# A change to a kernel

A Trainium2 kernel in raw Bass. Each change is traced through the code before it is run; then its result is given, and at the end why.

## The inputs

From the reference program:

~~~python
D_MODEL = 1024
BATCH = 1
SEQ = 256
DEPTH = 1
FOX_HEADS = 8
FOX_HEAD_DIM = 128
FOX_WIDTH = FOX_HEADS * FOX_HEAD_DIM
FOX_BLOCK = 128
GDN_HEADS = 8
GDN_HEAD_K = 128
GDN_HEAD_V = 128
GDN_K_WIDTH = GDN_HEADS * GDN_HEAD_K
GDN_V_WIDTH = GDN_HEADS * GDN_HEAD_V
GDN_CONV = 4
GDN_CONV_CH = 2 * GDN_K_WIDTH + GDN_V_WIDTH
GDN_CHUNK = 64
D_FF = 2816
FFN_CONV = 3
EPS = 1e-6
IN_SIZES = (FOX_WIDTH, FOX_WIDTH, FOX_WIDTH, FOX_HEADS,
            GDN_K_WIDTH, GDN_K_WIDTH, GDN_V_WIDTH, GDN_HEADS, GDN_HEADS, GDN_V_WIDTH,
            D_MODEL, D_MODEL)
D_IN = sum(IN_SIZES)
GRID_W = 64
NA_WIDTH = D_MODEL // 2
NA_HEADS = 8
NA_HEAD_DIM = NA_WIDTH // NA_HEADS
WIN_ROWS_MAX = 8
WIN_COLS = 16
POOL_WIDTH = D_MODEL - NA_WIDTH
POOL_WINDOWS = (2, 4, 8, 16)
POOL_GROUPS = len(POOL_WINDOWS)
POOL_GROUP_DIM = POOL_WIDTH // POOL_GROUPS
MIX_WIDTH = NA_WIDTH + POOL_WIDTH
IN_WIDTH = 3 * NA_WIDTH + POOL_WIDTH
D_FF_2 = -(-8 * D_MODEL // (3 * 256)) * 256
def setup_inputs(seed=0):
    out = dict(first_inputs(seed))
    for name, value in second_inputs(seed + 1).items():
        if name != "x":
            out[name + "_2"] = value
    return out
def setup_inputs(seed=0):
    import zlib
    import numpy as np
    out = dict(_drawn_inputs(seed))
    spreads = {}
    factors = {'gdn_norm': 2.929,
     'norm1_g_2': 4.546,
     'q_norm_g_2': 8.0,
     'k_norm_g_2': 8.0,
     'rpb_2': 19.992,
     'pool_scale_2': 5.232,
     'norm2_g_2': 12.524}
    for name, (base, spread) in spreads.items():
        noise = np.random.default_rng([zlib.crc32(name.encode()), seed]).standard_normal(out[name].shape)
        drawn = base * np.exp(spread * noise) if base else spread * noise
        out[name] = __import__('jax').numpy.asarray(drawn.astype(out[name].dtype))
    for name, factor in factors.items():
        out[name] = (out[name] * factor).astype(out[name].dtype)
    return out
~~~

## The kernel

This version passes the check below. Parts that the changes do not touch are left out, as marked.

~~~python
from contextlib import ExitStack
import numpy as np
import concourse.bass as bass
from concourse import mybir
F32 = mybir.dt.float32
F32R = mybir.dt.float32r
ALU = mybir.AluOpType
ACT = mybir.ActivationFunctionType
AX = mybir.AxisListType
P = 128
T = 256
TT = T // P
D = 1024
KD = D // P
HEADS = 8
DH = 128
UNITS = HEADS * TT
FF = 2816
KF = FF // P
# ... lines 20 to 26 stand in the diff
GRID_ROWS = T // GRID
WIN_COLS = 16
RPB_ROWS, RPB_COLS = 15, 31
NA_DIM = 64
NA_W = HEADS * NA_DIM
POOL_WINDOWS = (2, 4, 8, 16)
POOL_REACH = max(POOL_WINDOWS) // 2
BLOCK = 16
NBLK = P // BLOCK
SIZES = (D, D, D, HEADS, D, D, D, HEADS, HEADS, D, D, D)
C_FQ, C_FK, C_FV, C_FF, C_GQ, C_GK, C_GV, C_GA, C_GB, C_GZ, C_GF, C_GG = (sum(SIZES[:i]) for i in range(12))
# ... lines 38 to 42 left out
for _name, _n in (("norm_mix", KD), ("norm_ffn", KD), ("norm1", KD), ("norm2", KD), ("norm_final", KD), ("gconv", 24 * 4),
                  ("fconv", 2 * KF * 3), ("gdn_norm", 1), ("pool_scale", 4), ("qg", 1), ("kg", 1),
# ... lines 45 to 50 left out
for _name, _n in (("ident", P), ("upper", P), ("ones", 4), ("causal", P), ("decay_mask", P),
# ... lines 52 to 59 left out
DOWN_ORDER = [(k, c) for k in range(0, KF - 6, HALF) for c in range(2)] + [(k, c) for c in range(2) for k in (16, 20)]
def panels():
    out = []
    def add(product, x, fm, w, k0, kt, c0):
        out.append((product, x, "fm" if fm else "tm", w, k0, kt, c0, PW))
    def add_wide(product, x, w, k0, kt, c0, apart=PW):
        out.append((product, x, "wide", w, k0, kt, c0, apart))
    for k in (0, HALF):
        for j in range(2):
            add(("k", j), "mix", True, "w_in", k, HALF, C_GK + j * PW)
    for i, (kind, j) in enumerate(CONV_ORDER):
        c0 = {"k": C_GK, "q": C_GQ, "v": C_GV, "z": C_GZ}[kind]
        if kind == "z":
            add_wide((kind, j), "mix", "w_in", HALF * CONV_ORDER[:i].count((kind, j)), HALF, c0 + j * WIDE)
        else:
            add((kind, j), "mix", True, "w_in", 0, KD, c0 + j * PW)
    for j in range(2):
        for k in (0, HALF):
            add_wide(("fv", j), "mix", "w_in", k, HALF, C_FV + j * WIDE)
    for j in range(4):
        for kind, c0 in (("fq", C_FQ), ("fk", C_FK)):
            add((kind, j), "mix", True, "w_in", 0, KD, c0 + j * PW)
    for kind, x, w, c0 in (("gate_f", "mix", "w_in", C_GF), ("gate_g", "mix", "w_in", C_GG),
                           ("branch_f", "yf", "w_branch_fox", 0), ("branch_g", "yg", "w_branch_gdn", 0)):
        for j in range(4):
            add((kind, j), x, True, w, 0, KD, c0 + j * PW)
    for c in range(2):
        for k in (0, HALF):
            add_wide(("out", c), "y", "w_out", k, HALF, c * WIDE)
    for k in (0, HALF):
        for s in range(2):
            add(("up", s, 0), "ffn", True, "w_up", k, HALF, s * FF)
    for j in range(1, KF // 2):
        for s in range(2):
            add(("up", s, j), "ffn", True, "w_up", 0, KD, s * FF + j * PW)
    for k, c in DOWN_ORDER:
        add_wide(("down", c), "act", "w_down", k, min(HALF, KF - k), c * WIDE)
    for kind, j, c in (("qk2", 0, 0), ("qk2", 1, 1), ("u2", 0, 6), ("v2", 0, 4)):
        for k in (0, HALF):
            add_wide((kind, j), "norm1", "w_in_2", k, HALF, c * PW, 2 * PW if kind == "qk2" else PW)
    for k in (4, 0):
        for c in range(2):
            add_wide(("out2", c), "pooled" if k else "na", "w_out_2", k, HALF, c * WIDE)
    for k in (0, HALF):
        for s, w in enumerate(("w_gate_2", "w_up_2")):
            out.append((("up2", s, 0), "norm2", "hl", w, k, HALF, 0, PW))
    for j in range(1, KF // 2):
        for s, w in enumerate(("w_gate_2", "w_up_2")):
            out.append((("up2", s, j), "norm2", "hl", w, 0, KD, j * PW, PW))
    for k, c in DOWN_ORDER:
        add_wide(("down2", c), "act2", "w_down_2", k, min(HALF, KF - k), c * WIDE)
    return out
PLAN = panels()
HALVES = [(i, k, min(n, p[5] - k)) for i, p in enumerate(PLAN) for n in (2 if p[2] == "wide" else HALF,)
          for k in range(0, p[5], n)]
LANDED = [16 * sum(1 + (PLAN[j][7] != PW) for j in range(i % 3, i + 1, 3) if j != 3) for i in range(len(PLAN))]
# ... lines 116 to 151 left out
def build(nc, a, out, scratch_a, scratch_x, scratch_c):
    ctx = ExitStack()
    with ctx:
        def sem(name):
            return ctx.enter_context(nc.semaphore(name))
# ... lines 157 to 160 left out
        xhi, xlo = x_halves[:, 0], x_halves[:, 1]
        raw = [at(f"panel_raw{i}", [P, KD * PW], 3 + i) for i in range(3)]
        whi = [at(f"panel_hi{i}", [P, HALF * PW], 6 + i / 2, F32R) for i in range(4)]
        wlo = [at(f"panel_lo{i}", [P, HALF * PW], 8 + i / 2, F32R) for i in range(4)]
# ... lines 165 to 232 left out
        st = small("stats", [P, 176])
# ... lines 234 to 249 left out
        def PR(name):
            lo, hi = PARAMS[name]
            return prm[:, lo:hi]
        ident, upper, ones = C("ident"), C("upper"), C("ones")[:, 0:1].broadcast_to([P, P])
        minus_half = st[:, 127:128]
        x_sums = st[:, 0:4].rearrange("p (m c) -> p m c", m=2)
        row_sums = st[:, 0:8].rearrange("p (s m c) -> p s m c", s=2, m=2)
        rsq, half_rsq = st[:, 120:124], st[:, 124:126]
# ... lines 258 to 267 left out
        beta_u = st[:, 16:32]
        gc_u = st[:, 32:48]
        egc_u = st[:, 48:64]
        kdec_s = st[:, 64:72]
        s_u, inv_rk = st[:, 72:88], st[:, 160:176]
        ss_k, ss_q = st[:, 88:104], st[:, 104:120]
        nst = st[:, 48:48 + 32].rearrange("p (h c) -> p h c", c=4)
        def col2(i):
            return slice(i * PW, (i + 1) * PW)
        def wide(i):
            return slice(i * WIDE, (i + 1) * WIDE)
        def four_units(b):
            return slice(4 * b, 4 * b + 4)
        def fox_stats(hh):
            return st[:, 128 + 4 * hh:130 + 4 * hh], st[:, 130 + 4 * hh:132 + 4 * hh]
# ... lines 283 to 301 left out
        def qk_sums(j):
            return st[:, 16 * (1 + j):16 * (2 + j)]
        def fconv(s, j, c, back):
            w = PARAMS["fconv"][0] + (s * KF + 2 * j + c) * 3 + 2 - back
            return prm[:, w:w + 1]
        def gconv(p, c, back):
            w = PARAMS["gconv"][0] + (8 * KINDS[p[0]] + 2 * p[1] + c) * 4 + 3 - back
            return prm[:, w:w + 1]
        TOK = {"k": tok_k, "v": tok_v}
        def conv_rows(c):
            kind, j = CONVS[c]
            return (kT if kind == "k" else qT)[:, four_units(j), :].rearrange("p (f t) d -> p f (t d)", t=2)
        s_x = [[sem(f"x_landed{m}_{c}") for c in range(2)] for m in range(TT)]
# ... lines 315 to 320 stand in the diff
        s_minus_half, s_zeros = sem("minus_half_set"), sem("zeros_set")
        s_sq_act, s_sq_dve = sem("row_squares_by_act"), sem("row_squares_by_dve")
        s_gained = [sem(f"gained_h{c}") for c in range(2)]
        s_msum, s_mean, s_rms, s_rms2 = sem("square_sums"), sem("square_means"), sem("row_rms"), sem("row_rms_products")
        s_prm = sem("params_scaled")
        s_h_act, s_h_dve = sem("h_scaled_by_act"), sem("h_scaled_by_dve")
        s_xhi = sem("x_hi_turned")
# ... lines 328 to 367 left out
        rings = {"few": [0, 1], "fox": [2, 3], "side": [4, 5, 6, 7], "gemm": [0, 1, 2, 3]}
# ... lines 369 to 375 left out
        def bank_of(key):
            return banks[place[key][0]]
        def room(key):
            n, use = place[key]
            return [(s_emptied[n], use)] if use else []
        def filled(key):
            return s_filled[place[key][0]], fill[key]
        def empties(key):
            return s_emptied[place[key][0]]
        def emptied(key):
            n, use = place[key]
            return s_emptied[n], use + 1
        def will_fill(key):
            n = place[key][0]
            times[n] += 1
            fill[key] = times[n]
            return s_filled[n]
# ... lines 393 to 400 left out
        def side(key):
            return bank_for("side", key)
# ... lines 403 to 406 left out
        weights = {"w_in": a["w_in"][0], "w_branch_fox": a["w_branch_fox"][0], "w_branch_gdn": a["w_branch_gdn"][0],
# ... lines 408 to 410 left out
        def w_rows(w, k0, kt, c0, n):
            return w[k0 * P:(k0 + kt) * P, c0:c0 + n].rearrange("(k p) c -> p k c", p=P)
        def panel_view(flat, how, k0, kt):
            n = WIDE if how == "wide" else PW
            return flat[:, k0 * n:(k0 + kt) * n].rearrange("p (k c) -> p k c", c=n)
        def raw_view(i, k0, kt):
            return panel_view(raw[i % 3], PLAN[i][2], k0 + (HALF if i == 3 else 0), kt)
        def raw_landed(i):
            return (s_raw_4th, 16) if i == 3 else (s_raw[i % 3], LANDED[i])
# ... lines 420 to 422 left out
        X_OF = {"mix": (xhi, xlo), "ffn": (xhi, xlo), "norm1": (xhi, xlo), "norm2": (xhi, xlo), "yf": (yfh, yfl),
                "yg": (ygh, ygl), "y": (yh, yl), "act": (acth, actl), "act2": (acth, actl), "na": (mixh, mixl),
                "pooled": (mixh, mixl)}
        def x_ready(x, kx):
            j = kx // 2
            if x in ("mix", "ffn", "norm1", "norm2"):
# ... lines 429 to 445 left out
        def tensor_program(e):
            def mm(o, l, r, start=True, stop=True):
                return e.matmul(o, l, r, start=start, stop=stop, skip_group_check=True)
            waited = set()
            def gemm(n):
                i, k0, kt = HALVES[n - 1]
                key, x, how, _, kp, _, _, _ = PLAN[i]
                first, last = n - 1 == FIRST_HALF[key], n == END[key]
                two = how in ("wide", "hl")
                targets = [(*key, 0), (*key, 1)] if two else [key]
                if first:
                    for target in targets:
# ... lines 458 to 474 stand in the diff
                            mm(o, hi[:, k, js], x_halves[:, :, kx, :], begin and k == 0, False)
                            i_ = mm(o[:, 0:T], lo[:, k, js], xh[:, kx, :], False, last and k == kt - 1)
                            continue
                        for m, (xx, ww) in enumerate(((xh, hi), (xl, hi), (xh, lo))):
                            l, r = (ww[:, k, js], xx[:, kx, :]) if how == "fm" else (xx[:, kx, js], ww[:, k, :])
                            i_ = mm(o, l, r, begin and k == 0 and m == 0, last and k == kt - 1 and m == 2)
                    if two and last and j == 0:
                        i_.then_inc(will_fill(targets[0]), 1)
                i_.then_inc(s_half, 1)
            def turn_x(x, j):
                key = ("turn", x, j)
                b3 = pairs(side(key))
                for s, v in room(key):
                    e.wait_ge(s, v)
                for k in range(2):
# ... lines 490 to 495 stand in the diff
                bank = side(key)
                for s, v in room(key):
                    e.wait_ge(s, v)
                e.wait_ge(s_rms, order)
                for m in range(TT):
                    i_ = e.transpose(bank[:, m * P:(m + 1) * P], rsq[:, m:m + 1].broadcast_to([P, P]), ident)
                i_.then_inc(will_fill(key), 1)
            def conv_turn(c):
                key = ("conv_turn", c)
                b4 = units(side(key))
                src = conv_rows(c) if CONVS[c][0] == "k" else conv_tmp[SEQ.index(CONVS[c]) % 4]
                for s, v in room(key):
                    e.wait_ge(s, v)
                e.wait_ge(s_gated, c + 1)
                for f in range(2):
                    for t in range(TT):
                        i_ = e.transpose(b4[:, 2 * f + t, :], src[:, f, t * P:(t + 1) * P], ident)
                i_.then_inc(will_fill(key), 1)
            def q_sums(c):
                key = ("q_sums", c)
                bank = side(key)
                for s, v in room(key):
# ... lines 518 to 526 left out
                i_.then_inc(will_fill(key), 1)
            def gates_pe(stage):
                key = ("gates", stage)
                bank = side(key)
                for s, v in room(key):
                    e.wait_ge(s, v)
                if stage == 0:
                    e.wait_ge(s_sm_lo, 1)
                    for k in range(KD):
                        for m, (xx, ww) in enumerate(((xhi, wsmh), (xlo, wsmh), (xhi, wsml))):
                            i_ = mm(bank[0:SMALL, 0:T], ww[:, k, :], xx[:, k, :], k == 0 and m == 0,
                                    k == KD - 1 and m == 2)
                if stage == 1:
                    e.wait_ge(*emptied(("gates", 0)))
                    for m in range(TT):
                        i_ = e.transpose(bank[:, m * SMALL:(m + 1) * SMALL], gateT[:, m * P:(m + 1) * P],
                                         ident[0:SMALL, 0:SMALL])
# ... lines 544 to 550 left out
                if stage == 3:
                    for b0, c0 in ((0, 0), (256, 8)):
                        mm(bank[0:8, b0:b0 + 128], lg0[:, c0:c0 + 8], upper)
                        if c0 == 0:
                            mm(bank[0:8, b0 + 128:b0 + 256], lg0[:, 0:8], ones, True, False)
                        i_ = mm(bank[0:8, b0 + 128:b0 + 256], lg1[:, c0:c0 + 8], upper, c0 != 0, True)
                i_.then_inc(will_fill(key), 1)
            def turn_units(name, src, b):
                key = (name, b)
                b4 = units(side(key))
                for s, v in room(key):
                    e.wait_ge(s, v)
                for u in range(4):
                    i_ = e.transpose(b4[:, u, :], src[:, 4 * b + u, :], ident)
                i_.then_inc(will_fill(key), 1)
            def products_kk(name, rhs, b):
                key = (name, b)
                b4 = units(side(key))
                for s, v in room(key):
# ... lines 570 to 572 left out
                i_.then_inc(will_fill(key), 1)
            def px_16(b):
                key = ("px", 0, b)
                bank = of_16(side(key))
                for s, v in room(key):
# ... lines 578 to 583 left out
                i_.then_inc(will_fill(key), 1)
            def xp_16(b):
# ... lines 586 to 594 left out
                i_.then_inc(will_fill(key), 1)
            def x_turn(b):
# ... lines 597 to 605 left out
                i_.then_inc(will_fill(key), 1)
            def px_32(b):
# ... lines 608 to 616 left out
                i_.then_inc(will_fill(key), 1)
            def xp_32(b):
# ... lines 619 to 627 left out
                i_.then_inc(will_fill(key), 1)
            def px_64(b):
# ... lines 630 to 637 left out
                i_.then_inc(will_fill(key), 1)
            def xp_64(b):
# ... lines 640 to 647 left out
                i_.then_inc(will_fill(key), 1)
            def x_turn2(b):
# ... lines 650 to 656 left out
                i_.then_inc(will_fill(key), 1)
            def four(name, b, terms):
# ... lines 659 to 666 left out
                i_.then_inc(will_fill(key), 1)
# ... lines 668 to 698 left out
            def fox_scores(hh):
# ... lines 700 to 706 left out
                mm(bank[:, P:3 * P], qfT[:, hh, P:T], kfT[:, hh, :]).then_inc(will_fill(key), 1)
            def fox_turn(hh):
# ... lines 709 to 713 left out
                for u in range(3):
                    i_ = e.transpose(bank[:, u * P:(u + 1) * P], fox_p[hh % 3][:, u * P:(u + 1) * P], ident)
                i_.then_inc(will_fill(key), 1)
            def fox_values(hh):
                key = ("fox_y", hh)
                bank = bank_for("fox", key)
                for s, v in room(key):
# ... lines 721 to 727 left out
                mm(bank[:, P:T], vf[:, 1, vs], pT[:, 2 * P:3 * P], False, True).then_inc(will_fill(key), 1)
            def qk_turn(j, s_):
                key = ("qk_turn", j, s_)
                b3 = pairs(side(key))
                for s, v in room(key):
                    e.wait_ge(s, v)
                e.wait_ge(s_n_tok, j + 1)
                for f in range(2):
                    for m in range(TT):
                        i_ = e.transpose(b3[:, f, m * P:(m + 1) * P], qk2[:, j, m, s_, f * P:(f + 1) * P], ident)
                i_.then_inc(will_fill(key), 1)
            def na_scores(pair):
                heads = (2 * pair, 2 * pair + 1)
                for hh in heads:
                    side(("na_s", hh))
                    for s, v in room(("na_s", hh)):
# ... lines 744 to 746 left out
                for m in range(TT):
                    for p0, hh in zip((0, NA_DIM), heads):
                        i_ = mm(pairs(bank_of(("na_s", hh)))[:, m, :],
                                q2T[p0:p0 + NA_DIM, pair, m * P:(m + 1) * P], k2T[p0:p0 + NA_DIM, pair, :])
                        if m == TT - 1:
                            i_.then_inc(will_fill(("na_s", hh)), 1)
            def na_turn(hh):
                key = ("na_t", hh)
                c3 = pairs(side(key))
                for s, v in room(key):
                    e.wait_ge(s, v)
                e.wait_ge(s_na_norm, hh + 1)
                for k in range(2):
                    for m in range(TT):
                        i_ = e.transpose(c3[:, k, m * P:(m + 1) * P], na_p[hh % 4][:, m, k * P:(k + 1) * P], ident)
                i_.then_inc(will_fill(key), 1)
            def na_values(pair):
                key = ("na_y", pair)
                bank = side(key)
                for s, v in room(key):
# ... lines 767 to 771 left out
                for k in range(2):
                    for p0, hh in ((0, 2 * pair), (NA_DIM, 2 * pair + 1)):
                        i_ = mm(bank[p0:p0 + NA_DIM, 0:T], v2[:, k, hh * NA_DIM:(hh + 1) * NA_DIM],
                                na_pT[hh % 4][:, k, :], k == 0, k == 1)
                i_.then_inc(will_fill(key), 1)
            def pool_mean(g):
                key = ("pool_m", g)
                bank = side(key)
                for s, v in room(key):
# ... lines 781 to 787 left out
                i_.then_inc(will_fill(key), 1)
            def pool_out(g):
                key = ("pool_y", g)
                bank = side(key)
                for s, v in room(key):
                    e.wait_ge(s, v)
                e.wait_ge(*emptied(("pool_m", g)))
                e.wait_ge(s_wpool, 16)
                mm(bank[:, 0:T], wpool[:, g, :], poolT[:, g, :]).then_inc(will_fill(key), 1)
            e.wait_ge(s_zeros, 1)
            for _ in range(WARM_UP):
                mm(banks[0], zeros[:, 0:P], zeros)
# ... lines 800 to 806 stand in the diff
                    for j in range(2, 4):
                        e.wait_ge(s_h_act, j - 1)
                        e.wait_ge(s_h_dve, j + 3)
                        turn_x("mix", j)
                if n in (15, 17, 25, 27):
                    gates_pe((15, 17, 25, 27).index(n))
                if n - 6 in CONV_AT and CONVS[CONV_AT[n - 6]][0] == "q":
# ... lines 814 to 858 left out
                for x, kind in (("ffn", "out"), ("norm1", "down"), ("norm2", "out2")):
                    for c in range(2):
                        if n == END[kind, c] + 1:
                            for m in range(TT):
                                e.wait_ge(*emptied((kind, c, m)))
                            for j in (2 * c, 2 * c + 1):
                                turn_x(x, j)
                if n == END["out", 1] + 3:
                    row_factor("ffn", 2)
                if n == END["out2", 1] + 3:
                    row_factor("norm2", 5)
# ... lines 870 to 883 left out
        def scalar_program(e):
            def copy(o, i_, scale=1.0):
                return e.activation(o, i_, ACT.Copy, scale=scale)
            def split(n):
                if n > STEPS:
                    return
                i, k0, kt = HALVES[n - 1]
                e.wait_ge(*raw_landed(i))
                if n > 4:
                    e.wait_ge(s_half, n - 4)
                how = PLAN[i][2]
                copy(panel_view(whi[(n - 1) % 4], how, 0, kt), raw_view(i, k0, kt)).then_inc(s_hi, 1)
# ... lines 896 to 900 left out
            def turn_x(x, j, gain):
                b3 = pairs(bank_of(("turn", x, j)))
                e.wait_ge(*filled(("turn", x, j)))
                for k in range(2):
                    f = 2 * j + k
                    i_ = copy(xhi[:, f, :], b3[:, k, :], gain[:, f:f + 1])
                i_.then_inc(s_xhi, 1)
            def row_factor(x):
                e.wait_ge(*filled(("row", x)))
                copy(norm_row, bank_of(("row", x))[:, 0:T]).then_inc(empties(("row", x)), 1)
# ... lines 911 to 933 left out
            def conv_out(c):
# ... lines 935 to 937 left out
                if kind == "k":
                    copy(tok_k[:, four_units(j), :], bank).then_inc(empties(("conv_turn", c)), 1)
# ... lines 940 to 967 left out
            def scaled_keys(dst, tile, scales, heads, s_done):
                for hh in heads:
                    copy(dst[:, hh, :], tok_k[:, 2 * hh + tile, :], scales[hh]).then_inc(s_done, 1)
# ... lines 971 to 977 left out
            def turned(name, dst, b):
                e.wait_ge(*filled((name, b)))
                copy(dst[:, four_units(b), :], units(bank_of((name, b)))).then_inc(empties((name, b)), 1)
            def px_16():
                e.wait_ge(*filled(("px", 0, 1)))
                copy(of_pairs(PX[0], 0)[:, units_8(1)], of_16(bank_of(("px", 0, 1)))).then_inc(empties(("px", 0, 1)), 1)
# ... lines 984 to 1000 left out
            def four(name, b, dst, scale=1.0):
                e.wait_ge(*filled((name, b)))
                copy(dst, units(bank_of((name, b))), scale).then_inc(empties((name, b)), 1)
# ... lines 1004 to 1016 left out
            def fox_turned(hh):
# ... lines 1018 to 1020 left out
                copy(fox_pT[hh % 2], bank_of(("fox_t", hh))[:, 0:3 * P]).then_inc(empties(("fox_t", hh)), 1)
            def fox_hi(hh):
                e.wait_ge(*filled(("fox_y", hh)))
                copy(yfh[:, hh, :], bank_of(("fox_y", hh))[:, 0:T]).then_inc(s_yf_hi, 1)
            def fox_project(kind, j):
                e.wait_ge(*product((kind, j)))
                dst, scale = (qfT, float(DH) ** -0.5) if kind == "fq" else (kfT, 1.0)
                copy(dst[:, 2 * j:2 * j + 2, :], pairs(bank_of((kind, j))), scale).then_inc(empties((kind, j)), 1)
# ... lines 1029 to 1032 left out
            def mix_hi(j):
                e.wait_ge(s_mixed, j + 1)
                copy(yh[:, 2 * j:2 * j + 2, :], gate_g[:, 2 * j:2 * j + 2, :]).then_inc(s_y_hi, 1)
            def ffn_copy(s, j):
# ... lines 1037 to 1039 left out
                for c in range(2):
                    i_ = copy(ff_acc[j % 2][s][:, c, :], ff_raw[(2 * j + s) % 3][:, c, :], fconv(s, j, c, 0))
# ... lines 1042 to 1047 left out
            def ffn_hi(j):
                e.wait_ge(s_f_mul, j + 1)
                copy(acth[:, 2 * j:2 * j + 2, :], ff_tanh[j % 4]).then_inc(s_f_hi, 1)
            def by_token(kind, j):
                dst = {"qk2": qk2[:, j].rearrange("p t s c -> p t (s c)"), "u2": u2, "v2": v2}[kind]
                e.wait_ge(s_rms2, 3)
                for m in range(TT):
                    e.wait_ge(*product_of((kind, j), m))
                    copy(dst[:, m, :], bank_of((kind, j, m)), rsq[:, 2 + m:3 + m]).then_inc(empties((kind, j, m)), 1)
# ... lines 1057 to 1062 left out
            def qk_turned(j, s_):
# ... lines 1064 to 1066 left out
                dst, gain = (k2T, "kg") if s_ else (q2T, "qg")
                copy(dst[:, 2 * j:2 * j + 2, :], pairs(bank_of(("qk_turn", j, s_))), PR(gain)) \
# ... lines 1069 to 1076 left out
            def na_turned(hh):
# ... lines 1078 to 1080 left out
                copy(na_pT[hh % 4], pairs(bank_of(("na_t", hh)))).then_inc(empties(("na_t", hh)), 1)
            def na_hi(pair):
                e.wait_ge(*filled(("na_y", pair)))
                copy(mixh[:, pair, :], bank_of(("na_y", pair))[:, 0:T]).then_inc(s_na_hi, 1)
            def pool_hi(g):
                e.wait_ge(*filled(("pool_y", g)))
                copy(mixh[:, 4 + g, :], bank_of(("pool_y", g))[:, 0:T], PR("pool_scale")[:, g:g + 1]) \
                    .then_inc(s_pool_hi, 1)
            def ffn2_low(s, j):
                if j >= 2:
                    e.wait_ge(s_g_mul, j - 1)
                for m in range(2):
                    e.wait_ge(*product_of(("up2", s, j), m))
                    copy(ff_acc[j % 2][s][:, m, :], bank_of(("up2", s, j, m))[:, T:2 * T]).then_inc(s_g_low, 1)
# ... lines 1095 to 1099 left out
            def ffn2_hi(j):
                e.wait_ge(s_g_mul, j + 1)
                copy(acth[:, 2 * j:2 * j + 2, :], f2_tanh[j % 4]).then_inc(s_g_hi, 1)
            x_rows = a["x"][0].rearrange("(t p) d -> p t d", p=P)
            for c in range(2):
                e.dma_start(h[:, 1, wide(c)], x_rows[:, 1, wide(c)]).then_inc(s_x[1][c], 16)
            e.dma_start(prm, a["params"]).then_inc(s_params, 16)
# ... lines 1107 to 1116 stand in the diff
                copy(h[:, 0, col2(j)], h[:, 0, col2(j)], rsq[:, 0:1]).then_inc(s_h_act, 1)
# ... lines 1118 to 1123 stand in the diff
                    e.wait_ge(s_small_f, 16)
                    e.wait_ge(s_small_ab, 16)
                    copy(wsmh, wsm).then_inc(s_sm_hi, 1)
                if n == 19:
                    e.wait_ge(s_gv, GV_ABS)
                    e.activation(em, em, ACT.Exp).then_inc(s_ga, 1)
                    e.activation(beta_u.rearrange("p (h t) -> p h t", t=2), gsm[:, :, 16:24].rearrange("p t c -> p c t"),
                                 ACT.Tanh, scale=0.5).then_inc(s_ga, 1)
                    e.activation(coef[:, 8:16], PR("a_log"), ACT.Exp).then_inc(s_ga, 1)
# ... lines 1133 to 1181 left out
                if n == 57:
                    for b in range(2):
                        e.wait_ge(*filled(("x_turn2", b)))
                        copy(X[0:64, units_8(b), :], bank_of(("x_turn2", b))[0:64].rearrange(
# ... lines 1186 to 1203 left out
                if n == 76:
                    for b in range(4):
                        e.wait_ge(*filled(("yg", b)))
                        copy(ygh[:, 2 * b:2 * b + 2, :].rearrange("p h (t q) -> p (h t) q", t=2),
                             units(bank_of(("yg", b))), PR("gdn_norm")).then_inc(s_yg_hi, 1)
# ... lines 1209 to 1284 left out
        def vector_program(e):
            def split(n):
                if n > STEPS:
                    return
                i, k0, kt = HALVES[n - 1]
                w = (n - 1) % 4
                e.wait_ge(s_hi, n)
                hi, lo = (panel_view(x[w], PLAN[i][2], 0, kt) for x in (whi, wlo))
                e.tensor_tensor(lo, raw_view(i, k0, kt), hi.bitcast(F32),
                                ALU.subtract).then_inc(s_lo, 1)
# ... lines 1295 to 1305 left out
            def turn_x(x, j, gain, order):
                b3 = pairs(bank_of(("turn", x, j)))
                e.wait_ge(s_xhi, order)
                for k in range(2):
                    f = 2 * j + k
                    i_ = e.scalar_tensor_tensor(xlo[:, f, :], b3[:, k, :], gain[:, f:f + 1], xhi[:, f, :].bitcast(F32),
                                                ALU.mult, ALU.subtract)
                i_.then_inc(empties(("turn", x, j)), 1)
# ... lines 1314 to 1403 left out
            def gates_sums():
# ... lines 1405 to 1408 left out
                e.tensor_tensor(kdec_s, cum[:, 16:24], cum[:, 0:8], ALU.subtract).then_inc(s_gv, 1)
# ... lines 1410 to 1472 left out
            def xp_64():
                first, second = BLOCKS_64
                for b in range(2):
                    dst = XT[first, units_8(b), second]
                    e.wait_ge(*filled(("xp", 2, b)))
                    e.tensor_tensor(dst, dst, bank_of(("xp", 2, b))[first].rearrange("p (u w) -> p u w", u=8),
                                    ALU.subtract).then_inc(empties(("xp", 2, b)), 1)
# ... lines 1480 to 1486 left out
            def fox_bias(hh):
                nm, _ = fox_stats(hh)
# ... lines 1489 to 1497 left out
            def fox_normalise(hh):
                _, sums = fox_stats(hh)
# ... lines 1500 to 1506 left out
            def fox_lo(hh):
                e.wait_ge(s_yf_hi, hh + 1)
                e.tensor_tensor(yfl[:, hh, :], bank_of(("fox_y", hh))[:, 0:T], yfh[:, hh, :].bitcast(F32),
                                ALU.subtract).then_inc(empties(("fox_y", hh)), 1)
# ... lines 1511 to 1515 left out
            def mix_lo(j):
                e.wait_ge(s_y_hi, j + 1)
                e.tensor_tensor(yl[:, 2 * j:2 * j + 2, :], gate_g[:, 2 * j:2 * j + 2, :],
                                yh[:, 2 * j:2 * j + 2, :].bitcast(F32), ALU.subtract).then_inc(s_y, 1)
# ... lines 1520 to 1535 left out
            def add_scaled_to_h(c):
                for m in range(TT):
                    e.wait_ge(*product_of(("down2", c), m))
                    e.scalar_tensor_tensor(h[:, m, wide(c)], bank_of(("down2", c, m)), half_rsq[:, m:m + 1],
                                           h[:, m, wide(c)], ALU.mult, ALU.add).then_inc(empties(("down2", c, m)), 1)
# ... lines 1541 to 1547 left out
            def ffn_taps(s, j):
                q = 2 * j + s
                acc, raw_ = ff_acc[j % 2][s], ff_raw[q % 3]
                for back in (1, 2):
                    for c in range(2):
# ... lines 1553 to 1556 left out
                        e.scalar_tensor_tensor(acc[:, c, back:], raw_[:, c, 0:T - back], fconv(s, j, c, back),
# ... lines 1558 to 1562 left out
            def ffn_lo(j):
                e.wait_ge(s_f_hi, j + 1)
                e.tensor_tensor(actl[:, 2 * j:2 * j + 2, :], ff_tanh[j % 4], acth[:, 2 * j:2 * j + 2, :].bitcast(F32),
                                ALU.subtract).then_inc(s_f_lo, 1)
# ... lines 1567 to 1570 left out
            def qk_means(j):
                e.wait_ge(s_n_sq, j + 1)
                e.tensor_reduce(qk_sums(j).rearrange("p (t h) -> p t h", t=2), sq2.rearrange(
                    "p t s (h d) -> p t (s h) d", d=NA_DIM), AX.X, ALU.add).then_inc(s_n_ss, 1)
                e.wait_ge(s_n_ss, j + 1)
                e.tensor_scalar(qk_sums(j), qk_sums(j), 1.0 / NA_DIM, EPS, ALU.mult, ALU.add).then_inc(s_n_ms, 1)
            def qk_normalise(j):
                s4 = qk2[:, j].rearrange("p t s (h d) -> p (t s h) d", d=NA_DIM)
                e.wait_ge(s_n_rs, j + 1)
                e.tensor_tensor(s4, s4, qk_sums(j).unsqueeze(2).broadcast_to([P, 16, NA_DIM]), ALU.mult) \
# ... lines 1581 to 1600 left out
            def na_lo(pair):
                e.wait_ge(s_na_hi, pair + 1)
                e.tensor_tensor(mixl[:, pair, :], bank_of(("na_y", pair))[:, 0:T],
                                mixh[:, pair, :].bitcast(F32), ALU.subtract).then_inc(empties(("na_y", pair)), 1)
# ... lines 1605 to 1607 left out
            def pool_lo(g):
                e.wait_ge(s_pool_hi, g + 1)
                e.scalar_tensor_tensor(mixl[:, 4 + g, :], bank_of(("pool_y", g))[:, 0:T], PR("pool_scale")[:, g:g + 1],
                                       mixh[:, 4 + g, :].bitcast(F32), ALU.mult, ALU.subtract) \
                    .then_inc(empties(("pool_y", g)), 1)
            def ffn2_scaled(s, j):
# ... lines 1614 to 1617 left out
                if s == 0:
                    if j == 0:
                        e.wait_ge(*emptied(("row", "norm2")))
# ... lines 1621 to 1626 left out
                e.scalar_tensor_tensor(th, th, 1.0, ff_acc[j % 2][0], ALU.add, ALU.mult).then_inc(s_g_stt, 1)
            def ffn2_lo(j):
                e.wait_ge(s_g_hi, j + 1)
                e.tensor_tensor(actl[:, 2 * j:2 * j + 2, :], f2_tanh[j % 4], acth[:, 2 * j:2 * j + 2, :].bitcast(F32),
                                ALU.subtract).then_inc(s_g_lo, 1)
            e.memset(zeros, 0.0).then_inc(s_zeros, 1)
            for c in range(2):
# ... lines 1634 to 1645 stand in the diff
                e.wait_ge(s_sq_act, c + 1)
            for j in range(2):
# ... lines 1648 to 1662 stand in the diff
                    e.wait_ge(s_sm_hi, 1)
                    e.tensor_tensor(wsml, wsm, wsmh.bitcast(F32), ALU.subtract).then_inc(s_sm_lo, 1)
                if n == 15:
                    e.wait_ge(*filled(("gates", 0)))
                    e.tensor_copy(gateT, bank_of(("gates", 0))[0:SMALL, 0:T]).then_inc(empties(("gates", 0)), 1)
                if n == 17:
                    gates_1()
# ... lines 1670 to 1770 left out
                if n == 65:
                    for m, s in enumerate(UNIT_HALVES):
                        e.wait_ge(s_osq, m + 1)
                        e.tensor_reduce(st[:, s], o_squares[:, s, :], AX.X, ALU.add).then_inc(s_oss, 1)
                if n == 66:
                    e.wait_ge(s_oss, 2)
                    e.wait_ge(s_q_eps, 1)
                    e.scalar_tensor_tensor(st[:, 0:16], st[:, 0:16], 1.0 / DH, ss_q, ALU.mult, ALU.add) \
                        .then_inc(s_o_ms, 1)
                if n == 73:
                    e.wait_ge(s_o_rs, 1)
                    e.wait_ge(s_ogz, 2)
                    for s in UNIT_HALVES:
                        e.tensor_tensor(o_tok[:, s, :], o_tok[:, s, :], per_unit(st[:, s], 8), ALU.mult) \
                            .then_inc(s_on, 1)
                if n == 76:
                    for b in range(4):
# ... lines 1788 to 1790 left out
                        e.scalar_tensor_tensor(lo, units(bank_of(("yg", b))), PR("gdn_norm"), hi.bitcast(F32), ALU.mult,
                                               ALU.subtract).then_inc(empties(("yg", b)), 1)
# ... lines 1793 to 1798 left out
                for j in range(4):
                    if j < 2 and n == END["fv", j]:
                        for m in range(TT):
                            e.wait_ge(*product_of(("fv", j), m))
                            e.tensor_copy(vf[:, m, wide(j)], bank_of(("fv", j, m))).then_inc(empties(("fv", j, m)), 1)
                    if n == min(END["branch_g", j] + 1, END["branch_g", 3]) and j < 3:
                        mix_lo(j)
                    if n == END["branch_f", j]:
                        branch("branch_f", j, gate_f, s_gate_f)
                    if n == END["branch_g", j]:
                        branch("branch_g", j, gate_g, s_gate_g)
                if n == END["branch_g", 3]:
# ... lines 1811 to 1817 stand in the diff
                        if n == END[kind, c] + 1:
                            if x == "norm1" and c == 0:
                                e.wait_ge(s_gained[0], 1)
                                row_squares(row_sums[:, 1, 1, c:c + 1], norm_gain[c], first + 2 * c + 2)
                            for j in (2 * c, 2 * c + 1):
                                turn_x(x, j, PR(gain), turn0 + j + 1)
                            if x == "norm1" and c == 1:
# ... lines 1825 to 1827 left out
                        if n == END[kind, c]:
                            if x == "norm2":
# ... lines 1830 to 1833 left out
                            row_squares(row_sums[:, 0, 1, c:c + 1], h[:, :, wide(c)],
                                        first + (2 * c if x == "norm1" else c) + 1)
                    if n == END[kind, 1] + 1:
                        S = 2 if x == "norm1" else 1
                        row_means(rsq[:, 0:2 * S].rearrange("p (s m) -> p s m", s=S), row_sums[:, 0:S],
                                  *{"ffn": (2, 4), "norm1": (3, 8), "norm2": (4, 10)}[x])
                        if x == "norm1":
# ... lines 1841 to 1849 left out
                if n - 3 in TAIL_AT and TAIL_AT[n - 3] != KF // 2 - 2:
# ... lines 1851 to 1855 left out
                for s, j in UP_AT.get(n, ()):
                    if j == 0 and s == 0:
                        e.wait_ge(*emptied(("row", "ffn")))
                    ffn_scaled(s, j)
                if n == END["up", 1, KF // 2 - 1]:
                    ffn_lo(KF // 2 - 2)
# ... lines 1862 to 1894 left out
        def pool_program(e):
# ... lines 1896 to 1906 left out
            def gained():
# ... lines 1908 to 1910 left out
                e.tensor_tensor(norm_gain[0], h[:, :, wide(0)],
                                gain_final[:, wide(0)].unsqueeze(1).broadcast_to([P, TT, WIDE]), ALU.mult) \
# ... lines 1913 to 1928 left out
            for n in range(1, STEPS + 1):
# ... lines 1930 to 1935 left out
                if n == 66:
                    e.wait_ge(s_o_ms, 1)
                    power(st[:, 0:16], 16).then_inc(s_o_rs, 1)
# ... lines 1939 to 1977 left out
        def sync_program(e):
            def fetch(i):
                if i >= len(PLAN):
                    return
                _, _, how, w, k0, kt, c0, apart = PLAN[i]
                if i > 3:
                    e.wait_ge(s_lo, LAST_HALF[i - 3] + 1)
                dst = raw_view(i, 0, kt)
                parts = 2 if apart != PW else 1
                n = dst.shape[-1] // parts
                for s in range(parts):
# ... lines 1989 to 1998 stand in the diff
                    fetch(i + 3)
            for n in range(1, STEPS + 1):
                for i in range(len(PLAN)):
                    if LAST_HALF[i] + 1 == n + 3:
                        fetch(i + 3)
                if n == 3:
                    e.dma_start(wsm[:, :, 0:HEADS], w_rows(weights["w_in"], 0, KD, C_FF, HEADS)).then_inc(s_small_f, 16)
                    e.dma_start(wsm[:, :, HEADS:SMALL], w_rows(weights["w_in"], 0, KD, C_GA, 2 * HEADS)) \
# ... lines 2007 to 2026 left out
                if n == 48:
# ... lines 2028 to 2033 left out
                    for m, mat in enumerate((X, XT)):
                        e.wait_ge(s_blk_back[m], 16)
                        for b in range(NBLK):
                            c0 = (b if m else b % 4) * BLOCK
                            e.dma_start(mat[b * BLOCK:(b + 1) * BLOCK, :, c0:c0 + BLOCK],
                                        scratch_x[m, b].rearrange("u s t -> s u t")).then_inc(s_inv_in[m], 16)
                if n == END["branch_g", 3]:
                    e.wait_ge(s_ogz, 2)
                    e.dma_start(h, x_rows).then_inc(s_h_in, 16)
# ... lines 2043 to 2051 left out
                if n == END["up", 1, KF // 2 - 1]:
                    norm_final = a["norm_final"]
                    e.dma_start(gain_final, bass.AP(tensor=norm_final.tensor, offset=norm_final.offset,
                                                    ap=[[0, P], [1, D]])).then_inc(s_gain, 16)
            out_rows = out[0].rearrange("(t p) d -> p t d", p=P)
            for c in range(2):
                for m in range(TT):
                    e.wait_ge(*emptied(("down2", c, m)))
                    e.dma_start(out_rows[:, m, wide(c)], h[:, m, wide(c)]).then_inc(s_out, 16)
# ... lines 2061 to 2068 left out
def _constants():
    c = np.zeros((P, N_CONSTS), np.float32)
    i, j = np.indices((P, P))
    c[:, slice(*CONSTS["ident"])] = np.eye(P)
# ... lines 2073 to 2101 left out
    for name, v in (("norm_mix", tiles(g("norm_mix")[0])), ("norm_ffn", tiles(g("norm_ffn")[0])),
                    ("norm1", tiles(g("norm1_g_2")[0])), ("norm2", tiles(g("norm2_g_2")[0])),
                    ("norm_final", tiles(g("norm_final"))),
                    ("gconv", g("gdn_conv_w")[0].reshape(4, 24, P).transpose(2, 1, 0).reshape(P, 96)),
                    ("fconv", g("ffn_conv_w")[0].reshape(3, 2 * KF, P).transpose(2, 1, 0).reshape(P, 2 * KF * 3)),
                    ("gdn_norm", g("gdn_norm").T), ("pool_scale", tiles(g("pool_scale_2")[0])),
                    ("qg", np.tile(g("q_norm_g_2")[0], 2)[:, None]), ("kg", np.tile(g("k_norm_g_2")[0], 2)[:, None]),
# ... lines 2109 to 2128 left out
~~~

## The check

Each version is built for the chip and then run in the instruction-level simulator with its race detector on. The run must end, and the outputs must be finite and agree with the reference within bounds. A version can fail by a data race, a semaphore race, a deadlock, NaN or inf, wrong values, a read of memory that it has not written, or a refusal by the build. The simulator fills memory that was never written with NaN and refuses most reads of bytes that still belong to an earlier tile.

## Change 1, to the kernel above

~~~diff
--- before.py
+++ after.py
@@ -20,7 +20,7 @@
 PW = 256
 WIDE = 2 * PW
 HALF = 4
-WARM_UP = 4
+WARM_UP = 5
 EPS = 1e-6
 NEG = -1e30
 GRID = 64
@@ -315,6 +315,8 @@
         s_ident, s_consts, s_params = sem("identity_landed"), sem("constants_landed"), sem("params_landed")
         s_small_f, s_small_ab = sem("small_f_landed"), sem("small_ab_landed")
         s_raw, s_raw_4th = [sem(f"panel_landed{i}") for i in range(3)], sem("fourth_panel_landed")
+        s_raw_1st, s_hi_1st, s_lo_1st = sem("first_part_landed"), sem("first_part_hi_split"), sem("first_part_lo_split")
+        s_xhi_1st = sem("first_x_hi_turned")
         s_hi, s_lo, s_half = sem("half_hi_split"), sem("half_lo_split"), sem("half_multiplied")
         s_filled = [sem(f"bank_filled{i}") for i in range(8)]
         s_emptied = [sem(f"bank_emptied{i}") for i in range(8)]
@@ -458,17 +460,24 @@
                         bank_for(ring_of(key), target)
                 xh, xl = X_OF[x]
                 hi, lo = (panel_view(w[(n - 1) % 4], how, 0, kt) for w in (whi, wlo))
-                e.wait_ge(s_lo, n)
-                for j in range(2):
+                for j, ks, landed in [(j, ks, landed) for ks, landed in
+                                      (((range(2), (s_lo_1st, 1)), (range(2, HALF), (s_lo, 1))) if n == 1 else
+                                       ((range(kt), (s_lo, n)),)) for j in range(2)]:
+                    if j == 0:
+                        e.wait_ge(*landed)
                     js = slice(j * P, (j + 1) * P)
                     if first and j < len(targets):
                         for s, v in room(targets[j]):
                             e.wait_ge(s, v)
                     o = bank_of(targets[j]) if two else bank_of(key)[:, j * 256:(j + 1) * 256]
                     begin = first and (two or j == 0)
-                    for k in range(kt):
+                    for k in ks:
                         kx = kp + k0 + k
-                        if (x, kx // 2) not in waited:
+                        if x == "mix" and kx < HALF:
+                            if (x, kx) not in waited:
+                                waited.add((x, kx))
+                                e.wait_ge(*emptied(("turn_1st", kx)))
+                        elif (x, kx // 2) not in waited:
                             waited.add((x, kx // 2))
                             e.wait_ge(*x_ready(x, kx))
                         if how == "hl":
@@ -490,6 +499,14 @@
                     for m in range(TT):
                         f = 2 * j + k
                         i_ = e.transpose(b3[:, k, m * P:(m + 1) * P], h[:, m, f * P:(f + 1) * P], ident)
+                i_.then_inc(will_fill(key), 1)
+            def turn_x_1st(f):
+                key = ("turn_1st", f)
+                bank = side(key)
+                for s, v in room(key):
+                    e.wait_ge(s, v)
+                for m in range(TT):
+                    i_ = e.transpose(bank[:, m * P:(m + 1) * P], h[:, m, f * P:(f + 1) * P], ident)
                 i_.then_inc(will_fill(key), 1)
             def row_factor(x, order):
                 key = ("row", x)
@@ -800,7 +817,8 @@
             e.wait_ge(s_ident, 16)
             for j in range(2):
                 e.wait_ge(s_h_dve, 2 * j + 2)
-                turn_x("mix", j)
+                for f in (2 * j, 2 * j + 1):
+                    turn_x_1st(f)
             for n in range(1, STEPS + 1):
                 gemm(n)
                 if n == 1:
@@ -1107,10 +1125,14 @@
             for c in range(2):
                 e.wait_ge(s_x[0][c], 16)
                 row_squares(x_sums[:, 0, c:c + 1], h[:, :, wide(c)], c + 1)
-            split(1)
-            e.wait_ge(s_prm, 1)
-            for j in range(2):
-                turn_x("mix", j, PR("norm_mix"))
+            e.wait_ge(s_raw_1st, 16)
+            copy(panel_view(whi[0], "fm", 0, 2), raw_view(0, 0, 2)).then_inc(s_hi_1st, 1)
+            e.wait_ge(*raw_landed(0))
+            copy(panel_view(whi[0], "fm", 2, 2), raw_view(0, 2, 2)).then_inc(s_hi, 1)
+            e.wait_ge(s_params, 16)
+            for f in range(HALF):
+                e.wait_ge(*filled(("turn_1st", f)))
+                copy(xhi[:, f, :], bank_of(("turn_1st", f))[:, 0:T], PR("norm_mix")[:, f:f + 1]).then_inc(s_xhi_1st, 1)
             split(2)
             e.wait_ge(s_rms, 1)
             for j in range(2, 4):
@@ -1118,6 +1140,7 @@
             split(3)
             for j in range(2, 4):
                 turn_x("mix", j, PR("norm_mix"))
+            e.wait_ge(s_prm, 1)
             for n in range(1, STEPS + 1):
                 split(n + 3)
                 if n == 13:
@@ -1634,12 +1657,9 @@
                 e.wait_ge(s_x[1][c], 16)
                 row_squares(x_sums[:, 1, c:c + 1], h[:, :, wide(c)], c + 1)
             row_means(rsq[:, 0:2], x_sums, 1, 2)
-            e.wait_ge(s_params, 16)
-            e.tensor_scalar(PR("gconv"), PR("gconv"), 0.5, None, ALU.mult)
-            e.tensor_scalar(PR("fconv")[:, 0:KF * 3], PR("fconv")[:, 0:KF * 3], 0.5, None, ALU.mult)
-            e.tensor_scalar(PR("gdn_norm"), PR("gdn_norm"), 0.5, None, ALU.mult)
-            e.tensor_tensor(PR("norm1"), PR("norm1"), PR("norm_final"), ALU.mult)
-            e.tensor_scalar(PR("qg"), PR("qg"), float(NA_DIM) ** -0.5, None, ALU.mult).then_inc(s_prm, 1)
+            e.wait_ge(s_hi_1st, 1)
+            e.tensor_tensor(panel_view(wlo[0], "fm", 0, 2), raw_view(0, 0, 2),
+                            panel_view(whi[0], "fm", 0, 2).bitcast(F32), ALU.subtract).then_inc(s_lo_1st, 1)
             e.wait_ge(s_rms, 1)
             for c in range(2):
                 e.wait_ge(s_x[0][c], 16)
@@ -1648,15 +1668,26 @@
                 for m in range(TT):
                     e.tensor_scalar(h[:, m, col2(j)], h[:, m, col2(j)], rsq[:, m:m + 1], None, ALU.mult) \
                         .then_inc(s_h_dve, 1)
-            split(1)
-            for j in range(2):
-                turn_x("mix", j, PR("norm_mix"), j + 1)
+            e.wait_ge(s_hi, 1)
+            e.tensor_tensor(panel_view(wlo[0], "fm", 2, 2), raw_view(0, 2, 2),
+                            panel_view(whi[0], "fm", 2, 2).bitcast(F32), ALU.subtract).then_inc(s_lo, 1)
+            e.wait_ge(s_params, 16)
+            for f in range(HALF):
+                e.wait_ge(s_xhi_1st, f + 1)
+                e.scalar_tensor_tensor(xlo[:, f, :], bank_of(("turn_1st", f))[:, 0:T], PR("norm_mix")[:, f:f + 1],
+                                       xhi[:, f, :].bitcast(F32), ALU.mult, ALU.subtract) \
+                    .then_inc(empties(("turn_1st", f)), 1)
             split(2)
             for j in range(2, 4):
                 e.tensor_scalar(h[:, 1, col2(j)], h[:, 1, col2(j)], rsq[:, 1:2], None, ALU.mult).then_inc(s_h_dve, 1)
             split(3)
             for j in range(2, 4):
-                turn_x("mix", j, PR("norm_mix"), j + 1)
+                turn_x("mix", j, PR("norm_mix"), j - 1)
+            e.tensor_scalar(PR("gconv"), PR("gconv"), 0.5, None, ALU.mult)
+            e.tensor_scalar(PR("fconv")[:, 0:KF * 3], PR("fconv")[:, 0:KF * 3], 0.5, None, ALU.mult)
+            e.tensor_scalar(PR("gdn_norm"), PR("gdn_norm"), 0.5, None, ALU.mult)
+            e.tensor_tensor(PR("norm1"), PR("norm1"), PR("norm_final"), ALU.mult)
+            e.tensor_scalar(PR("qg"), PR("qg"), float(NA_DIM) ** -0.5, None, ALU.mult).then_inc(s_prm, 1)
             for n in range(1, STEPS + 1):
                 split(n + 3)
                 if n == 13:
@@ -1811,7 +1842,7 @@
                     mix_lo(3)
                 for x, kind, gain, first in (("ffn", "out", "norm_ffn", 2), ("norm1", "down", "norm1", 4),
                                              ("norm2", "out2", "norm2", 8)):
-                    turn0 = {"ffn": 4, "norm1": 8, "norm2": 12}[x]
+                    turn0 = {"ffn": 2, "norm1": 6, "norm2": 10}[x]
                     if n == END[kind, 0] and x == "ffn":
                         e.wait_ge(s_h_in, 16)
                     for c in range(2):
@@ -1989,10 +2020,13 @@
                     e.dma_start(dst[:, :, s * n:(s + 1) * n], w_rows(weights[w], k0, kt, c0 + s * apart, n)) \
                         .then_inc(raw_landed(i)[0], 16)
             x_rows = a["x"][0].rearrange("(t p) d -> p t d", p=P)
-            for c in range(2):
-                e.dma_start(h[:, 0, wide(c)], x_rows[:, 0, wide(c)]).then_inc(s_x[0][c], 16)
+            e.dma_start(h[:, 0, wide(0)], x_rows[:, 0, wide(0)]).then_inc(s_x[0][0], 16)
             e.dma_start(cst[:, 0:P], a["constants"][:, 0:P]).then_inc(s_ident, 16)
-            for i in range(3):
+            e.dma_start(h[:, 0, wide(1)], x_rows[:, 0, wide(1)]).then_inc(s_x[0][1], 16)
+            _, _, _, w, k0, _, c0, _ = PLAN[0]
+            e.dma_start(raw_view(0, 0, 2), w_rows(weights[w], k0, 2, c0, PW)).then_inc(s_raw_1st, 16)
+            e.dma_start(raw_view(0, 2, 2), w_rows(weights[w], k0 + 2, 2, c0, PW)).then_inc(raw_landed(0)[0], 16)
+            for i in (1, 2):
                 fetch(i)
             for i in range(3):
                 if LAST_HALF[i] + 1 <= 3:
~~~

### Trace

1. The diff, hunk by hunk:
 - `WARM_UP` goes from 4 to 5, one more warm-up matmul into `banks[0]`.
 - New semaphores `s_raw_1st`, `s_hi_1st`, `s_lo_1st`, `s_xhi_1st`.
 - `gemm`: half 1 runs as k 0..1 after `s_lo_1st`, then k 2..3 after `s_lo`. The x waits for "mix" with kx < 4 become per-tile on `("turn_1st", kx)`, recorded in `waited`.
 - New `turn_x_1st(f)`: one 256-column transpose pair per side bank. The PE start calls it for f = 0..3.
 - Scalar: split 1 is cut in two, four `turn_1st` copies go into `xhi`, and the `s_prm` wait moves down.
 - Vector: split 1 is cut in two, four `xlo` writes are new, the parameter scaling moves down, mix orders become j - 1, and `turn0` falls by 2.
 - Sync: panel 0 arrives as two DMAs, and the identity goes ahead of the second x half.

2. Warm-up. A fifth `mm(banks[0], ...)` runs on the same engine into the same bank. The first matmul of gemm(1) has start set at j = 0, k = 0, m = 0, and the Trainium skill's PSUM page says this clears the written bits of the whole bank over the written quadrants. This is harmless.

3. Panel 0. Does the split DMA still meet its waits? Part one fills columns 0..511 of `raw[0]` and raises `s_raw_1st` to 16. Part two fills 512..1023 and raises `s_raw[0]` to 16, which is `LANDED[0]`. Panel 3 lies at k0 + 4, from column 1024, and has its own semaphore. Each in-flight part has its own semaphore, so neither wait can be met by the other's increments.

4. Split 1. Scalar writes `whi[0]` 0..511 and raises `s_hi_1st`; then it writes 512..1023 and raises `s_hi` to 1. Vector waits on each and raises `s_lo_1st`, then `s_lo` to 1. The totals of `s_hi` and `s_lo` per half stay one, so `s_lo` ≥ n elsewhere keeps its meaning. The operands are SBUF tensors with the same types as `split` uses.

5. gemm(1) order. The pairs run (j0, k0..1), (j1, k0..1), (j0, k2..3), (j1, k2..3). `begin` is true only for j = 0, so with k = 0, m = 0 there is one start. The later k = 2 matmuls have start false and accumulate. `room` is waited on twice for j = 0, with no effect. The sums remain right.

6. Side banks. The keys `turn_1st` 0..3 take four places in the ring 4, 5, 6, 7; `("turn","mix",2)` and `3` then reuse two of them. Vector empties each `turn_1st` key once after its `xlo` write, and scalar reads the bank earlier, ordered by `s_xhi_1st` ≥ f + 1. Is there a cycle? PE reaches turn mix 2 after gemm(1), which itself needs all four emptied, and vector's emptying needs only scalar's copies and the fills. No cycle appears in the printed lines.

7. Counts of `s_xhi`. Mix 2 and 3 give 1 and 2, matching `j - 1`. The ffn turns give 3..6 with turn0 = 2, norm1 7..10 with 6, norm2 11..14 with 10. All agree.

8. Parameters. The early readers use only `norm_mix`, which the scaling does not write, after `s_params` ≥ 16 on each engine. Scalar waits `s_prm` after its mix turns and before its main loop; vector raises it after its own mix turns, which need only scalar work issued before that wait. This cannot deadlock, and scalar's uses of scaled values in the loop come after the wait.

9. The set `waited`. The new branch stores `(x, kx)` for kx 0..3; the old branch stores `(x, kx // 2)`. Do the names meet? In gemm(1), kp = 0 and k0 = 0, so the entries added are ("mix",0), ("mix",1), ("mix",2), ("mix",3). For kx = 4 and 5, `kx // 2` is 2; for 6 and 7 it is 3. Both pairs are already in the set. The test `elif (x, kx // 2) not in waited` is therefore false for every kx from 4 to 7, and `e.wait_ge(*x_ready(x, kx))` is never emitted for "mix".

10. Does another wait cover these tiles? The first halves are PLAN[0], PLAN[1] with k = 0 and PLAN[2], PLAN[3] with k = 4, since `for k in (0, HALF)` is the outer loop. So gemm(3) reads `xhi` and `xlo` tiles 4..7 first. Its printed waits are `s_lo` ≥ 3 and no room, because the key ("k",0) was opened in gemm(1).
 Vector issues `split(3)`, which raises `s_lo` to 3, before `turn_x("mix", j, ..., j - 1)`, which writes `xlo` tiles 4..7. Scalar issues `split(3)` before its `turn_x`, which writes `xhi` tiles 4..7. Thus `s_lo` = 3 says nothing of either write.

11. Could PE's own work order them? PE issued the transposes for mix 2 and 3 after gemm(1). Their room waits concern `turn_1st` 0 and 1, and the copies out of those banks run on scalar and vector afterwards. The next printed side-bank users come at n = 15 and later. Some lines of the PE loop are left out, but nothing printed between gemm(1) and gemm(3) waits for the mix turns to be emptied. The Trainium skill's overview says engines synchronise only through semaphores, so the matmuls of gemm(3) and the writes of `xhi[:, 4..7]` and `xlo[:, 4..7]` are unordered.

12. How it shows. If the writes are late, the matmuls read bytes that were not yet written by the turns, perhaps NaN or old contents. If they happen to be early, the values come out right but nothing orders the pair. The race holds on every timing; the NaN or unwritten read depends on timing.

13. Weighing. The DMA split, bank reuse, semaphore counts and parameter move all close. The collision of keys in `waited` removes the waits for mix tiles 4..7, and gemm(3) is the first victim. The forecast is a data race between TensorE reads in gemm(3) and ScalarE and VectorE writes of the x halves, with an unwritten read or NaN as a lesser possibility on late writes.

Verdict before the run: it fails with a data race (chance of passing: 3 in 100).

### Result

The version failed with a data race.

~~~text
RaceCondition: Single-core race (core 0)
READ(x_halves_49) without proper synchronization with prior op WRITE(x_halves_49) which is Activation instruction #16, but this READ is only synchronized with Activation instructions through #15.
Prior Instruction I-6213 : ACT Activation wait:S[bank_filled4]>=2 out=[dt.float32r@x_halves_49_set+1024:[[4096, 128], [1, 256]]] in=[dt.float32@bank4_set:[[512, 128], [1, 256]], 0, dt.float32@params_148_set+4:[[299, 128], [1, 1]], 0] func=ActivationFunctionType.Copy 
Current Instruction I-254 :  PE Matmult wait:S[half_lo_split]>=3 out=[dt.float32@bank0_set:[[512, 128], [1, 256]]] in=[dt.float32r@x_halves_49_set+1024:[[4096, 128], [1, 256]], dt.float32r@panel_hi2_55_set:[[1024, 128], [1, 128]]] start_tensor_calc=False stop_tensor_calc=False tile_size=(128, 128) tile_position=(0, 0) 
~~~

## Trying a fix

Steps 9 and 10: offset 1024 of `x_halves` is `xhi` tile 4 (4 * 256), written by ScalarE after `bank_filled4` reaches 2. The matmul waits only for `half_lo_split` at 3, as `("mix", 2)` was already in `waited`. The four early tiles need names of their own.

~~~diff
--- before.py
+++ after.py
@@ -475,6 +475,6 @@
                         kx = kp + k0 + k
                         if x == "mix" and kx < HALF:
-                            if (x, kx) not in waited:
-                                waited.add((x, kx))
+                            if ("turn_1st", kx) not in waited:
+                                waited.add(("turn_1st", kx))
                                 e.wait_ge(*emptied(("turn_1st", kx)))
                         elif (x, kx // 2) not in waited:
~~~

The first matmuls on tiles 4 and 6 again emit the `x_ready` wait, which likely names the emptied bank of the mix turn; VectorE raises that after `xlo`, and after ScalarE's `xhi` through `s_xhi`. No cycle appears: PE issues those turns before gemm(3), and both engines reach them without gemm(3). No count changes. The remaining risk is a fault the race hid, such as the shifted side banks or the later parameter scaling, in lines partly left out. Chance of passing: 88 in 100.

The patched version passed the check.

The run confirms that separate names end the reported race; the patched version was not run on a chip. The patch cures the fault: it brings back the skipped waits at tiles 4 and 6, adds no further order and gives up no part of the change. What `x_ready` names is a guess at left-out lines, marked "likely". A separate set for the early tiles would serve as well. No run tested the other hunks alone.

## Why change 1 failed

The deciding rule is in the code: one set, `waited`, with two meanings of an index, a tile and a pair of tiles. Before the change every key was `(x, kx // 2)`, so the pairs 2 and 3 were new when first met and their waits were emitted. A chip would be exposed too, since the Trainium skill's overview lets engines synchronise only through semaphores; a wrong result there is possible, depends on timing, and was not tried.

The trace in hindsight. The forecast was right. Step 9 decided it, and step 10 named the reader, the tiles and the wait that does not cover them; both hold. Step 11 rested partly on left-out lines of the PE loop, and said so; the result settles that no wait there covers the copy. The message names only the ScalarE write; the VectorE writes of `xlo` that step 13 adds are likely exposed the same way, since the same skipped wait guards them. The other hunks stand in the patched version, which passed.

To carry over. When a change adds a wait that shares a "seen" set with an older one, list the keys both put in and check that two keys are equal only where the wait emitted first covers the other, since a collision silently drops whichever wait comes later.
